# A change to a kernel

A Trainium2 kernel in Tile for eight cores. Each change is traced through the code before it is run; then its result is given, and at the end why.

## The inputs

From the reference program:

~~~python
D_MODEL = 1024
BATCH = 1
SEQ = 2048
DEPTH = 1
CHUNK = 64
Q_BLOCK = 2 * CHUNK
N_META = 16
HEAD_DIM = 64
SB_HEADS = 8
SB_WIDTH = SB_HEADS * HEAD_DIM
LRU_WIDTH = D_MODEL - SB_WIDTH
LRU_BLOCKS = 8
LRU_BLOCK_DIM = LRU_WIDTH // LRU_BLOCKS
LRU_C = 8.0
LRU_CONV = 4
D_FF = 2816
FFN_CONV = 3
IN_COLS = 3 * SB_WIDTH + 2 * LRU_WIDTH
EPS = 1e-6
kernel_name = "hymba_stickbreak_rglru_convffn"
_drawn_inputs = setup_float32
def setup_float32(seed: int = 0) -> dict:
    key = jax.random.key(0)
    ks = jax.random.split(key, 24)
    f32 = jnp.float32
    def nrm(k, shape, scale):
        return jax.random.normal(k, shape, f32) * scale
    a8 = jax.random.uniform(ks[12], (DEPTH, LRU_WIDTH), f32, 0.9, 0.999)
    a_base = a8 ** (1.0 / LRU_C)
    lru_lambda = jnp.log(a_base) - jnp.log1p(-a_base)
    return {
        "x": nrm(ks[0], (BATCH, SEQ, D_MODEL), 1.0),
        "meta_tokens": nrm(ks[1], (N_META, D_MODEL), 1.0),
        "norm1_g": 1.0 + nrm(ks[2], (DEPTH, D_MODEL), 0.01),
        "w_in": nrm(ks[3], (DEPTH, D_MODEL, IN_COLS), D_MODEL ** -0.5),
        "q_norm_g": 1.0 + nrm(ks[4], (DEPTH, HEAD_DIM), 0.01),
        "k_norm_g": 1.0 + nrm(ks[5], (DEPTH, HEAD_DIM), 0.01),
        "conv_w": nrm(ks[6], (DEPTH, LRU_CONV, LRU_WIDTH), LRU_CONV ** -0.5),
        "conv_b": nrm(ks[7], (DEPTH, LRU_WIDTH), 0.01),
        "w_rg_a": nrm(ks[8], (DEPTH, LRU_BLOCKS, LRU_BLOCK_DIM, LRU_BLOCK_DIM), LRU_BLOCK_DIM ** -0.5),
        "b_rg_a": nrm(ks[9], (DEPTH, LRU_WIDTH), 0.01),
        "w_rg_i": nrm(ks[10], (DEPTH, LRU_BLOCKS, LRU_BLOCK_DIM, LRU_BLOCK_DIM), LRU_BLOCK_DIM ** -0.5),
        "b_rg_i": nrm(ks[11], (DEPTH, LRU_WIDTH), 0.01),
        "lru_lambda": lru_lambda,
        "w_out": nrm(ks[13], (DEPTH, D_MODEL, D_MODEL), D_MODEL ** -0.5),
        "norm2_g": 1.0 + nrm(ks[14], (DEPTH, D_MODEL), 0.01),
        "w_ffn_in": nrm(ks[15], (DEPTH, D_MODEL, 2 * D_FF), D_MODEL ** -0.5),
        "ffn_conv_w": nrm(ks[16], (DEPTH, FFN_CONV, 2 * D_FF), FFN_CONV ** -0.5),
        "ffn_conv_b": nrm(ks[17], (DEPTH, 2 * D_FF), 0.01),
        "w_ffn_out": nrm(ks[18], (DEPTH, D_FF, D_MODEL), D_FF ** -0.5),
    }
def setup_float32(seed=0):
    import zlib
    import numpy as np
    out = dict(_drawn_inputs(seed))
    spreads = {}
    factors = {'norm1_g': 8.0,
     'q_norm_g': 51.186,
     'k_norm_g': 45.778,
     'b_rg_a': 47.665,
     'b_rg_i': 37.288,
     'norm2_g': 41.292,
     'ffn_conv_b': 40.565,
     'conv_b': 7.113}
    for name, (base, spread) in spreads.items():
        noise = np.random.default_rng([zlib.crc32(name.encode()), seed]).standard_normal(out[name].shape)
        drawn = base * np.exp(spread * noise) if base else spread * noise
        out[name] = __import__('jax').numpy.asarray(drawn.astype(out[name].dtype))
    for name, factor in factors.items():
        out[name] = (out[name] * factor).astype(out[name].dtype)
    return out
def setup_inputs():
    return {k: jnp.asarray(v).astype(jnp.bfloat16) for k, v in setup_float32(0).items()}
~~~

## The kernel

This version passes the check below. Parts that the changes do not touch are left out, as marked.

~~~python
import heapq
import concourse.bass as bass
import concourse.tile as tile
from concourse import mybir
F32 = mybir.dt.float32
BF = mybir.dt.bfloat16
AF = mybir.ActivationFunctionType
OP = mybir.AluOpType
RG = [list(range(8))]
EPS = 1e-6
ALL = ("core_a", "core_b", "hbm")
NB = 17
FIRST = 1040
NFF = 22
def input_shard_spec():
    return {
        "conv_w": (None, None, ALL),
        "conv_b": (None, ALL),
        "w_rg_a": (None, ALL, None, None),
        "b_rg_a": (None, ALL),
        "w_rg_i": (None, ALL, None, None),
        "b_rg_i": (None, ALL),
        "lru_lambda": (None, ALL),
# ... lines 24 to 28 left out
class Op:
    def __init__(self, eng, dur, fn, deps, prio, lat, acq, n):
        self.eng, self.dur, self.fn, self.prio, self.lat, self.acq, self.n = eng, dur, fn, prio, lat, acq, n
        self.deps = [d for d in deps if d is not None]
        self.succ = []
        self.rel = []
        self.tile = self.slot = None
        self.nrel = 0
# ... lines 37 to 44 stand in the diff
        for a in rel:
# ... lines 46 to 51 stand in the diff
    def run(self):
        for o in self.ops:
            o.left = len(o.deps)
            o.ready = 0.0
            for d in o.deps:
                d.succ.append(o)
        ev = []
        engs = {}
        cnt = [0]
        def push(t, kind, o):
            cnt[0] += 1
            heapq.heappush(ev, (t, cnt[0], kind, o))
        def avail(o, t):
# ... lines 65 to 72 stand in the diff
            for p in o.acq if isinstance(o.acq, (list, tuple)) else [o.acq]:
                if p.free:
                    o.slot = (p, p.free.pop(0))
                    o.tile = p.tiles[o.slot[1]]
                    return True
            return False
        for o in self.ops:
# ... lines 80 to 82 left out
        while ev:
            t = ev[0][0]
            while ev and ev[0][0] <= t + 1e-9:
                _, _, kind, o = heapq.heappop(ev)
                if kind == "avail":
                    avail(o, t)
                elif kind == "done":
                    for a in o.rel:
                        a.nrel -= 1
                        if a.nrel == 0:
                            a.slot[0].free.append(a.slot[1])
                    for s in o.succ:
                        s.left -= 1
                        s.ready = max(s.ready, t + (0.05 if s.eng == o.eng else self.X) + o.lat)
                        if s.left == 0:
                            push(max(t, s.ready), "avail", s)
            for e in engs.values():
                if e[0] > t + 1e-9 or not e[1]:
                    continue
# ... lines 102 to 109 stand in the diff
                        push(o.t1, "done", o)
                        push(o.t1, "wake", None)
                        break
                    skipped.append(x)
                for x in skipped:
                    heapq.heappush(e[1], x)
        stuck = [o for o in self.ops if o.eng is not None and o.t0 is None]
        assert not stuck, f"{len(stuck)} operations were never started"
        return order
def pe_t(cols):
    return cols / 1950.0 + 0.03
def act_t(n, psum=True, ptr=0):
    return n / 1200.0 + (0.051 if psum else 0.093) + 0.093 * ptr
# ... lines 123 to 129 stand in the diff
    V, S, G, PE, Q = nc.vector, nc.scalar, nc.gpsimd, nc.tensor, nc.sync
    x, meta, w_in = ins["x"], ins["meta_tokens"], ins["w_in"]
    pid = nc.partition_id()
    pools = []
    def pool(name, bufs=1, space=None):
        cm = tc.tile_pool(name=name, bufs=bufs, **({"space": space} if space else {}))
        p = cm.__enter__()
        pools.append(cm)
        return p
    cst = pool("cst")
    ar = pool("ar")
    off = [0]
    def arena(shape, dt, name, bufs=1):
        n = 1
        for v in shape[1:]:
            n *= v
        n = (n * (4 if dt == F32 else 2) + 31) // 32 * 32
        o = off[0]
        off[0] += n * bufs
        if bufs == 1:
            return lambda: ar.tile(shape, dt, name=name, tag=name, bufs=1, offset=o)
        return lambda: [ar.tile(shape, dt, name=f"{name}{i}", tag=f"{name}{i}", bufs=1, offset=o + i * n)
                        for i in range(bufs)]
    a_xT = arena([128, 8, NB * 128], BF, "xT")
    a_wg = arena([128, 8, 320], BF, "wg")
    a_par_r = arena([44, 5, 128], BF, "par_r")
    a_gq_b = arena([128, 2, 64], BF, "gq_b")
    a_g1r = arena([8, 128], BF, "g1r")
    a_st = arena([128, 8], F32, "st", 4)
    a_rr = arena([128, 3], F32, "rr", 4)
    a_jg = arena([128, 128], BF, "jg")
    a_jk = arena([128, 128], BF, "jk")
# ... lines 162 to 171 stand in the diff
    a_r2 = arena([128, 130], F32, "r2")
    a_A = arena([128, NFF, 128], BF, "A")
    a_t0, a_t1 = [arena([128, 128], F32, n, 4) for n in ("t0", "t1")]
    a_sg, a_ug = [arena([128, 128], F32, n, 3) for n in ("sg", "ug")]
    a_fo = arena([128, 1024], BF, "fo")
    a_w2 = arena([128, 1024], BF, "w2", 11)
    mmp = pool("mm", 1, bass.MemoryType.PSUM)
    mm = Slots([mmp.tile([128, 512], F32, name=f"mm{i}") for i in range(3)])
    zs = Slots([mmp.tile([128, 512], F32, name=f"z{i}") for i in range(2)])
    TPt = mmp.tile([128, 2, 512], BF, name="TPt")
    tps = Slots([TPt[:, i, 0:384] for i in range(2)])
    WTt = mmp.tile([128, 2, 4, 128], BF, name="WTt")
    wts = Slots([WTt[:, i] for i in range(2)])
    O4 = mmp.tile([128, 4, 64], F32, name="O4")
    os_ = Slots([O4[:, i, :] for i in range(4)])
# ... lines 187 to 192 stand in the diff
                    in_=w_in[0, :, bass.ds(pid * 64 + i * 512, 64)].rearrange("(k p) c -> p k c", p=128))
    V.memset(xT[:, :, 0:112], 0.0)
    Q.dma_start_transpose(out=xT[:, :, 112:128], in_=meta[:, :])
    for a, b in ((0, 256), (256, 512), (512, 1024), (1024, 1536), (1536, 2048)):
        Q.dma_start_transpose(out=xT[:, :, 128 + a:128 + b], in_=x[0, a:b, :])
    gq_b = a_gq_b()
    S.dma_start(out=gq_b[:, 0, :], in_=ins["q_norm_g"][0:1, :].to_broadcast([128, 64]))
    S.dma_start(out=gq_b[:, 1, :], in_=ins["k_norm_g"][0:1, :].to_broadcast([128, 64]))
    ident = cst.tile([128, 128], BF, name="ident")
    G.memset(ident[:], 1.0)
    G.affine_select(out=ident[:], in_=ident[:], compare_op=OP.is_equal, fill=0.0, base=0,
                    pattern=[[-1, 128]], channel_multiplier=1)
    maskneg = cst.tile([128, 128], BF, name="maskneg")
    G.memset(maskneg[:], 0.0)
    G.affine_select(out=maskneg[:], in_=maskneg[:], compare_op=OP.is_gt, fill=-1e30, base=0,
                    pattern=[[-1, 128]], channel_multiplier=1)
    onesb = cst.tile([128, 128], BF, name="onesb")
    V.memset(onesb[:], 1.0)
    mhalf = cst.tile([128, 3], F32, name="mhalf")
    V.memset(mhalf[:], -0.5)
    identm = cst.tile([128, 128], BF, name="identm")
    V.tensor_scalar(out=identm[:], in0=ident[:], scalar1=1.0 / 1024, scalar2=None, op0=OP.mult)
    epsb = cst.tile([128, 1], F32, name="epsb")
    V.memset(epsb[:], EPS)
    par_r = a_par_r()
    V.memset(par_r[:], 0.0)
    lp_b = cst.tile([128, 8], BF, name="lp_b")
    wa_b = cst.tile([128, 2, 128], BF, name="wa_b")
# ... lines 221 to 227 stand in the diff
    for t in range(3):
        Q.dma_start(out=par_r[:, t, :], in_=ins["ffn_conv_w"][0, t, :].rearrange("(k p) -> k p", p=128))
    Q.dma_start(out=par_r[:, 3, :], in_=ins["ffn_conv_b"][0, :].rearrange("(k p) -> k p", p=128))
    Q.dma_start(out=par_r[0:8, 4, :], in_=ins["norm2_g"][0, :].rearrange("(k p) -> k p", p=128))
    wo = cst.tile([128, 8, 1024], BF, name="wo")
    w1 = cst.tile([128, 8, 5632], BF, name="w1")
    pre = nc.dram_tensor("pre", [16, 2, 1024], BF)
    XH = cst.tile([128, 1024], BF, name="XH")
    XO = [cst.tile([128, 1024], BF, name=f"XO{h}") for h in range(2)]
    V.memset(XH[:], 0.0)
    Q.dma_start(out=pre[0, :, :], in_=meta[14:16, :])
    Q.dma_start(out=pre[1:16, :, :], in_=x[0].rearrange("(s p) d -> s p d", p=128)[0:15, 126:128, :])
    for hf in range(2):
        Q.dma_start(out=wo[hf * 64:hf * 64 + 64, :, :],
                    in_=ins["w_out"][0, hf * 512:hf * 512 + 512, :].rearrange("(r p) d -> p r d", p=64))
    for h in range(2):
        Q.dma_start(out=XH[2 * h:2 * h + 2, :], in_=pre[bass.ds(pid + 8 * h, 1), :, :].rearrange("o t d -> (o t) d"))
        Q.dma_start(out=XO[h][:], in_=x[0, bass.ds(pid * 128 + 1024 * h, 128), :])
    wf = ins["w_ffn_in"][0].rearrange("(k p) c -> p k c", p=128)
    for q in range(4):
# ... lines 248 to 253 stand in the diff
    V.tensor_copy(out=g1[:], in_=g1_ps)
    gqk = cst.tile([128, 64], F32, name="gqk")
    V.tensor_tensor(out=gqk[:], in0=gq_b[:, 0, :], in1=gq_b[:, 1, :], op=OP.mult)
    for k in range(8):
        V.tensor_scalar(out=wg[:, k, :], in0=wg[:, k, :], scalar1=g1[:, k:k + 1], scalar2=None, op0=OP.mult)
    T = cst.tile([128, 3, NB * 128], BF, name="T")
    VV = cst.tile([128, NB, 64], BF, name="VV")
    SB = [cst.tile([128, 8, 130], BF, name=f"SB{h}") for h in range(2)]
    RV = [cst.tile([128, 8, 130], BF, name=f"RV{h}") for h in range(2)]
    BBt = [cst.tile([128, 513], F32, name=f"BB{i}") for i in range(3)]
    for t in BBt:
        V.memset(t[:, 512:513], 1.0)
    BBs = Slots(BBt)
    Ps = Slots([cst.tile([128, 513], F32, name=f"P{i}") for i in range(4)])
    ws_ = Slots([cst.tile([128, 512], BF, name=f"wq{i}") for i in range(3)])
    wss = Slots([cst.tile([128, 4, 128], BF, name=f"wqs{i}") for i in range(3)])
    OBt = [cst.tile([128, 128], BF, name=f"OB{i}") for i in range(2)]
    for t in OBt:
        V.memset(t[:], 0.0)
# ... lines 273 to 282 stand in the diff
    for b in range(1, NB):
        T_x[b] = at((10, 10, 11, 11, 15, 15, 15, 15, 19, 19, 19, 19, 23, 23, 23, 23)[b - 1])
# ... lines 285 to 301 stand in the diff
                [o_pt], prio=180, rel=[o_pt])
    sts, rrs, pks, kns = [Slots(a()) for a in (a_st, a_rr, a_pk, a_kn)]
    jg, jk = a_jg(), a_jk()
    done_T, done_V = {}, {}
    def stage_a(b):
        p = 100 + b
        bs = slice(b * 128, b * 128 + 128)
        def f_mm():
            gr = mmo.tile
            for k in range(8):
                PE.matmul(gr[:, 0:128], lhsT=xT[:, k, bs], rhs=xT[:, k, bs], start=(k == 0), stop=(k == 7))
            for k in range(8):
                PE.matmul(gr[:, 128:448], lhsT=xT[:, k, bs], rhs=wg[:, k, :], start=(k == 0), stop=(k == 7))
        mmo = add("PE", pe_t(3584), f_mm, [T_W, T_x[b]], prio=p, acq=mm)
        def pp(a, e):
            return mmo.tile[:, 128 + a:128 + e]
        so = add("DVE", dve_t(128), lambda: V.scalar_tensor_tensor(
            out=jg[:], in0=mmo.tile[:, 0:128], scalar=1.0, in1=identm[:], op0=OP.mult, op1=OP.mult,
            accum_out=so.tile[:, 0:1]), [mmo], prio=p, acq=sts)
        so2 = add("DVE", 0.07, lambda: V.tensor_scalar(out=so.tile[:, 4:5], in0=so.tile[:, 0:1], scalar1=EPS,
                                                       scalar2=None, op0=OP.add), [so], prio=p)
        def f_sq():
            S.activation(out=jk[:, 0:64], in_=pp(0, 64), func=AF.Square, scale=0.125, accum_out=so.tile[:, 1:2])
            S.activation(out=jk[:, 64:128], in_=pp(64, 128), func=AF.Square, scale=0.125,
                         accum_out=so.tile[:, 2:3])
        sq = add("ACT", 0.4, f_sq, [so], prio=p)
        s3 = add("DVE", 0.07, lambda: V.scalar_tensor_tensor(
            out=so.tile[:, 5:7], in0=so.tile[:, 4:5].to_broadcast([128, 2]), scalar=EPS, in1=so.tile[:, 1:3],
            op0=OP.mult, op1=OP.add), [so2, sq], prio=p)
        rr = add("POOL", 0.85, lambda: G.tensor_tensor(out=rr.tile[:], in0=so.tile[:, 4:7], in1=mhalf[:], op=OP.pow),
                 [s3], prio=p, acq=rrs, rel=[so])
        kn = add("DVE", dve_t(64) + 0.06, lambda: V.scalar_tensor_tensor(
            out=kn.tile[:], in0=pp(64, 128), scalar=rr.tile[:, 2:3], in1=gqk[:], op0=OP.mult, op1=OP.mult),
            [rr], prio=p, acq=kns)
        kh = add("DVE", 0.1, lambda: V.tensor_copy(out=kh.tile[:, 0, :], in_=kn.tile[:]), [kn], prio=p, acq=pks)
        kl = add("POOL", 0.28, lambda: G.tensor_tensor(out=kh.tile[:, 1, :], in0=kn.tile[:], in1=kh.tile[:, 0, :],
                                                       op=OP.subtract), [kh], prio=p, rel=[kn])
        qo = add("ACT", 0.5, lambda: [
            S.activation(out=kh.tile[:, 2:4, :], in_=pp(0, 64).unsqueeze(1).to_broadcast([128, 2, 64]),
                         func=AF.Copy, scale=rr.tile[:, 1:2]),
            S.activation(out=kh.tile[:, 4:6, :], in_=pp(192, 320), func=AF.Copy, scale=rr.tile[:, 0:1])],
            [rr, kh], prio=p)
        vo = add("DVE", dve_t(64) + 0.06, lambda: V.tensor_scalar(
            out=VV[:, b, :], in0=pp(128, 192), scalar1=rr.tile[:, 0:1], scalar2=None, op0=OP.mult), [rr], prio=p)
        fin = add(None, 0.0, None, [qo, vo], rel=[mmo, rr])
# ... lines 347 to 355 stand in the diff
    def attention(j, p):
        chunks = []
        hi = j
        while hi >= 0:
            lo = max(0, hi - 3)
            chunks.append((lo, hi))
            hi = lo - 1
        prev = {"sc": None, "av": None, "o": None}
        for lo, hi in chunks:
            chunk(j, lo, hi, p, prev)
        o, av = prev["o"], prev["av"]
        ob = add("DVE", dve_t(64), lambda: V.tensor_copy(out=ob.tile[:, 0:64], in_=o.tile), [av], prio=p, acq=OBs,
                 rel=[o])
        ot = add("PE", pe_t(128), lambda: PE.transpose(ot.tile[:, 0:128], ob.tile[:], ident[:]), [ob], prio=p, acq=tps,
                 rel=[ob])
        def f_sb():
            if j > 0:
                V.tensor_copy(out=SB[(j - 1) // 8][0:64, (j - 1) % 8, 2:130], in_=ot.tile[0:64, 0:128])
# ... lines 374 to 379 stand in the diff
    def chunk(j, lo, hi, p, prev):
        nb = hi - lo + 1
        c0, c1 = lo * 128, (hi + 1) * 128
        s0 = 112 if (lo == 0 and j > 0) else c0
        n = c1 - s0
        f0 = 512 - n
        diag = hi == j
        def f_qk():
            z = qk.tile
            PE.matmul(z[:, 0:nb * 128], lhsT=T[:, 1, j * 128:j * 128 + 128], rhs=T[:, 0, c0:c1], start=True,
                      stop=not diag)
            if diag:
                PE.matmul(z[:, (nb - 1) * 128:nb * 128], lhsT=ident[:], rhs=maskneg[:], start=False, stop=True)
        qk = add("PE", pe_t(nb * 128 + (128 if diag else 0)), f_qk, [done_T[b] for b in range(lo, hi + 1)] + [done_T[j], last.get("qk")],
                 prio=p, acq=zs)
        sg = add("ACT", act_t(n), lambda: S.activation(out=sg.tile[:, f0:512], in_=qk.tile[:, s0 - c0:c1 - c0],
                                                       func=AF.Sigmoid, scale=-0.125), [qk, last.get("sg")], prio=p, acq=BBs, rel=[qk])
        psc = prev["sc"]
        def f_sc():
            B, P = sg.tile, so.tile
            V.tensor_tensor_scan(out=P[:, f0:513][:, ::-1], data0=B[:, f0:513][:, ::-1], data1=B[:, f0:513][:, ::-1],
                                 initial=(1.0 if psc is None else psc.tile[:, psc.f0:psc.f0 + 1]),
                                 op0=OP.mult, op1=OP.bypass)
# ... lines 403 to 418 stand in the diff
            o = prev["o"].tile
            for i in reversed(range(nb)):
                PE.matmul(o, lhsT=cp.tile[:, i, :], rhs=VV[:, lo + i, :], start=(lo + i == j), stop=(lo + i == 0))
        av = add("PE", pe_t(nb * 64), f_av, [cp, prev["av"]] + [done_V[b] for b in range(lo, hi + 1)], prio=p,
                 acq=os_ if first else None, rel=[cp])
        if first:
# ... lines 425 to 503 stand in the diff
        return add("ACT", act_t(n, True, 1), lambda: S.activation(out=dst[:, c0:c0 + n], in_=gp.tile[:, 0:n],
                                                                  func=AF.Sigmoid, bias=lp[:, 5 + i:6 + i]), [gp],
                   prio=p, rel=[gp])
    cms = {}
    def f_enter(key, so):
        cm = tc.collective(replica_groups=RG, shared_outs=[so], sems=1)
        cms[key] = (cm, cm.__enter__())
    def f_send(key, dst, src, **kw):
        cm, cc = cms[key]
        (recv,) = cc.sems
        inc = cc.remote_dma_broadcast_einops(dst, src, remote_sem=recv, **kw)
        cc.wait_inc(recv, inc, acquire=[dst])
        cm.__exit__(None, None, None)
    EV = [nc.dram_tensor(f"EV{h}", [8, 128, 1024], BF) for h in range(2)]
    def ffn_tiles():
        d = {}
        d["hT"], d["hb"], d["sq"], d["hn"], d["r2"], d["A"], d["fo"] = a_hT(), a_hb(), a_sq(), a_hn(), a_r2(), a_A(), a_fo()
        for k, f in (("t0", a_t0), ("t1", a_t1), ("sg", a_sg), ("ug", a_ug), ("w2", a_w2)):
            d[k] = Slots(f())
        return d
    def ffn(h, p, arr, banks, D, prev):
        hT, hb, sq, hn, r2, A, fo = [D[k] for k in ("hT", "hb", "sq", "hn", "r2", "A", "fo")]
        sqs, hns, hbs = [], [], []
        def m_op(m):
            ms = slice(m * 128, (m + 1) * 128)
            def f():
                ps = o.tile
                for r in range(8):
                    if r == 7:
                        PE.matmul(ps[:, 0:2], lhsT=XH[:, ms], rhs=ident[:, 2 * h:2 * h + 2], start=False, stop=False)
                        PE.matmul(ps[:, 2:130], lhsT=XO[h][:, ms], rhs=ident[:], start=False, stop=False)
                    PE.matmul(ps[:, 0:130], lhsT=wo[:, r, ms], rhs=RV[h][:, r, :], start=(r == 0), stop=(r == 7))
            o = add("PE", pe_t(1200), f, [arr, T_wo], prio=p, acq=banks)
            cp = add("DVE", dve_t(130), lambda: V.tensor_copy(out=hT[:, m, :], in_=o.tile[:, 0:130]), [o] + prev["in"],
# ... lines 538 to 540 left out
            b = add("POOL", 0.3, lambda: G.tensor_copy(out=hb[:, m, :], in_=hT[:, m, :]), [cp] + prev["out"], prio=p)
# ... lines 542 to 546 left out
        ss = add("PE", pe_t(1040), lambda: [PE.matmul(ss.tile[:, 0:130], lhsT=onesb[:], rhs=sq[:, m, :], start=(m == 0),
                                                      stop=(m == 7)) for m in range(8)], sqs, prio=p, acq=banks)
        q1 = add("ACT", act_t(130) + 2.6, lambda: S.activation(out=r2[:], in_=ss.tile[:, 0:130], func=AF.Sqrt,
                                                               scale=1.0 / 1024, bias=epsb[:]), [ss], prio=p - 500,
                 rel=[ss])
        q2 = add("DVE", 1.2, lambda: V.reciprocal(out=r2[:], in_=r2[:]), [q1], prio=p - 500)
        hn_o = [add("DVE", dve_t(130) + 0.06, lambda m=m: V.scalar_tensor_tensor(
            out=hn[:, m, :], in0=hT[:, m, :], scalar=par[:, 4, m:m + 1], in1=r2[:], op0=OP.mult, op1=OP.mult),
            [q2, o_par] + prev["in"], prio=p) for m in range(8)]
        w2o, A_o, in_ops = [], [], []
        def w2_op(i):
            o = add("SP", 0.75, lambda: Q.dma_start(out=o.tile[:], in_=ins["w_ffn_out"][0, i * 128:(i + 1) * 128, :]),
                    [arr if h == 0 else prev["w2go"]], prio=p + i, lat=2.3, acq=D["w2"])
            w2o.append(o)
        for i in range(NFF):
            w2_op(i)
        def cv_op(i, s):
            ch = s * NFF + i
            w1c = T_w1[0 if i < 6 else 1 if i < 11 else 2 if i < 16 else 3]
            o = add("PE", pe_t(1040), lambda: [PE.matmul(o.tile[:, 0:130], lhsT=w1[:, k, ch * 128:(ch + 1) * 128],
                                                         rhs=hn[:, k, :], start=(k == 0), stop=(k == 7))
                                               for k in range(8)], hn_o + [w1c], prio=p + 20 + i, acq=banks)
            in_ops.append(o)
            t0 = add("ACT", act_t(128, True, 2), lambda: S.activation(
                out=t0.tile[:], in_=o.tile[:, 2:130], func=AF.Identity, scale=par[:, 2, ch:ch + 1],
                bias=par[:, 3, ch:ch + 1]), [o], prio=p + 20 + i, acq=D["t0"])
            def f1():
                V.scalar_tensor_tensor(out=t0.tile[:], in0=o.tile[:, 1:129], scalar=par[:, 1, ch:ch + 1], in1=t0.tile[:],
                                       op0=OP.mult, op1=OP.add)
                V.scalar_tensor_tensor(out=t1.tile[:], in0=o.tile[:, 0:128], scalar=par[:, 0, ch:ch + 1], in1=t0.tile[:],
                                       op0=OP.mult, op1=OP.add)
            t1 = add("DVE", 0.44, f1, [t0], prio=p + 20 + i, acq=D["t1"], rel=[o, t0])
            return t1
        def pair(i):
            u, g = cv_op(i, 0), cv_op(i, 1)
            s = add("ACT", act_t(128, False), lambda: S.activation(out=s.tile[:], in_=g.tile[:], func=AF.Sigmoid), [g],
                    prio=p + 20 + i, acq=D["sg"])
# ... lines 584 to 591 stand in the diff
        res = []
        def out_i(i, d, po):
            ds_ = slice(d * 512, d * 512 + 512)
            def f():
                ps = po[0].tile
                PE.matmul(ps[:], lhsT=A[:, i, :], rhs=w2o[i].tile[:, ds_], start=(i == 0), stop=(i == NFF - 1))
                if i == 0:
                    for m in range(4):
                        PE.matmul(ps[:, m * 128:(m + 1) * 128], lhsT=hb[:, d * 4 + m, 2:130], rhs=ident[:],
                                  start=False, stop=False)
            o = add("PE", pe_t(512 + (512 if i == 0 else 0)), f, [A_o[i], w2o[i], po[-1] if po else None] + hbs
                    + (in_ops[-4:] if i == 0 else []),
                    prio=p + 60 + i, acq=banks if i == 0 else None, rel=[w2o[i]])
            po.append(o)
# ... lines 606 to 609 left out
        outs_ = [o for po in pos for o in po]
        for d in range(2):
            res.append(add("ACT", act_t(512), lambda d=d: S.copy(out=fo[:, d * 512:(d + 1) * 512], in_=pos[d][0].tile[:]),
                           [pos[d][-1]] + prev["sent"], prio=p + 90, rel=[pos[d][0]]))
        en = add("POOL", 0.3, lambda: f_enter(f"o{h}", EV[h][:, :, :]), [arr if h == 0 else prev["ev"], hn_o[-1]]
                 + prev["arr1"], prio=p - 600)
        sd = add("POOL", 0.5, lambda: f_send(f"o{h}", EV[h][:, :, :], fo[:], repeat="R p f -> S R p f"), res + [en],
                 prio=p - 600, lat=9.0)
# ... lines 618 to 624 stand in the diff
        attention(j, 200 + 10 * j)
    lru(150)
    en0 = add("POOL", 0.3, lambda: f_enter("x0", RV[0][:]), [done_T[12]], prio=0)
    sd0 = add("POOL", 0.5, lambda: f_send("x0", RV[0][:], SB[0][:], rearrange="R p S c -> S p R c"), sb_done[0] + [en0],
              prio=0, lat=3.5)
    arr0 = add(None, 0, None, [sd0])
    for j in range(9, NB):
        attention(j, 200 + 10 * j)
    en1 = add("POOL", 0.3, lambda: f_enter("x1", RV[1][:]), [arr0], prio=0, lat=3.0)
    sd1 = add("POOL", 0.5, lambda: f_send("x1", RV[1][:], SB[1][:], rearrange="R p S c -> S p R c"), sb_done[1] + [en1],
              prio=0, lat=3.5)
# ... lines 636 to 642 stand in the diff
            if o.fn is not None:
                o.fn()
    for cm in reversed(pools):
        cm.__exit__(None, None, None)
~~~

## The check

Each version is built for the chip and then run in the instruction-level simulator with its race detector on. The run must end, and the outputs must be finite and agree with the reference within bounds. A version can fail by a data race, a semaphore race, a deadlock, NaN or inf, wrong values, a read of memory that it has not written, or a refusal by the build. The simulator fills memory that was never written with NaN and refuses most reads of bytes that still belong to an earlier tile. Tile gives a tile its slot at its first write; tiles of one tag take their slots in the order in which the code first writes them, while other ready work may be reordered; a deadlock over slots is found when the kernel is built.

## Change 1, to the kernel above

~~~diff
--- before.py
+++ after.py
@@ -37,8 +37,11 @@
         self.t0 = self.t1 = None
 class Sched:
     X = 0.11
+    BIAS = 1.0
+    WAIT = 1.2
     def __init__(self):
         self.ops = []
+        self.marks = {}
     def add(self, eng, dur, fn, deps=(), prio=0, lat=0.0, acq=None, rel=()):
         o = Op(eng, dur, fn, deps, prio, lat, acq, len(self.ops))
         self.ops.append(o)
@@ -46,6 +49,10 @@
             if a is not None:
                 a.nrel += 1
                 o.rel.append(a)
+        return o
+    def flex(self, durs, fn, *args, **kw):
+        o = self.add("*", durs, None, *args, **kw)
+        o.fn = lambda: fn(o.eng)
         return o
     def at(self, t):
         return self.add(None, t, None)
@@ -65,8 +72,21 @@
             if o.eng is None:
                 push(t + o.dur, "done", o)
                 return
-            engs.setdefault(o.eng, [0.0, []])
-            heapq.heappush(engs[o.eng][1], (o.prio, o.n, o))
+            for i, e in enumerate(o.dur if isinstance(o.dur, dict) else (o.eng,)):
+                engs.setdefault(e, [0.0, [], e])
+                heapq.heappush(engs[e][1], (o.prio, o.n, o))
+        def backlog(o, e, t):
+            if not isinstance(o.dur, dict):
+                return True
+            first = next(iter(o.dur))
+            if e[2] == first:
+                return True
+            f = engs[first]
+            w = max(0.0, f[0] - t)
+            for _, _, q in f[1]:
+                if q is not o and q.t0 is None and (q.prio, q.n) < (o.prio, o.n):
+                    w += q.dur if not isinstance(q.dur, dict) else q.dur[first]
+            return w + o.dur[first] > self.BIAS * o.dur[e[2]] + self.WAIT
         def take(o):
             if o.acq is None:
                 return True
@@ -102,8 +122,12 @@
                 skipped = []
                 while e[1]:
                     x = heapq.heappop(e[1])
-                    if take(x[2]):
-                        o = x[2]
+                    o = x[2]
+                    if o.t0 is not None:
+                        continue
+                    if backlog(o, e, t) and take(o):
+                        if isinstance(o.dur, dict):
+                            o.eng, o.dur = e[2], o.dur[e[2]]
                         o.t0, o.t1 = t, t + o.dur
                         e[0] = o.t1
                         order.append(o)
@@ -123,7 +147,7 @@
 def dve_t(n, c=1.0):
     return n * c / 960.0 + 0.07
 def pool_t(n):
-    return n * 2.0 / 1200.0 + 0.18
+    return n * 2.56 / 1200.0 + 0.13
 def kernel(tc, ins, outs):
     nc = tc.nc
     out = outs[0]
@@ -162,10 +186,8 @@
     a_pk = arena([128, 6, 64], BF, "pk", 4)
     a_kn = arena([128, 64], F32, "kn", 4)
     off[0] = 0
-    a_XR = arena([128, 3 + FIRST], BF, "XR")
-    a_YG = arena([128, FIRST], BF, "YG")
-    a_xc, a_r, a_ii, a_a, a_th = [arena([128, FIRST], F32, n) for n in ("xc", "r", "ii", "a", "th")]
-    a_xcb = arena([128, FIRST], BF, "xcb")
+    a_r, a_a, a_th, a_u = [arena([128, FIRST], F32, n) for n in ("r", "a", "th", "u")]
+    a_xcb, a_ii, a_b, a_yb, a_gy, a_h = [arena([128, FIRST], BF, n) for n in ("xcb", "ii", "b", "yb", "gy", "h")]
     off[0] = 0
     a_hT = arena([128, 8, 130], F32, "hT")
     a_hb, a_sq, a_hn = [arena([128, 8, 130], BF, n) for n in ("hb", "sq", "hn")]
@@ -187,6 +209,10 @@
     wg = a_wg()
     xT = a_xT()
     g1r = a_g1r()
+    lam = cst.tile([128, 1], BF, name="lam")
+    with nc.allow_non_contiguous_dma(reason="small per-channel parameters"):
+        for hf in range(2):
+            Q.dma_start(out=lam[64 * hf:64 * hf + 64, :], in_=ins["lru_lambda"][0:1, :].rearrange("o c -> c o"))
     S.dma_start(out=g1r[:], in_=ins["norm1_g"][0, :].rearrange("(k p) -> k p", p=128))
     for i in range(5):
         S.dma_start(out=wg[:, :, i * 64:(i + 1) * 64],
@@ -221,7 +247,7 @@
     V.memset(wa_b[:], 0.0)
     with nc.allow_non_contiguous_dma(reason="small per-channel parameters"):
         S.dma_start(out=lp_b[0:64, 0:4], in_=ins["conv_w"][0].rearrange("t c -> c t"))
-        for n, nm in enumerate(("conv_b", "b_rg_a", "b_rg_i", "lru_lambda")):
+        for n, nm in enumerate(("conv_b", "b_rg_a", "b_rg_i")):
             S.dma_start(out=lp_b[0:64, 4 + n:5 + n], in_=ins[nm][0:1, :].rearrange("o c -> c o"))
         for n, nm in enumerate(("w_rg_a", "w_rg_i")):
             S.dma_start(out=wa_b[0:64, n, 0:64], in_=ins[nm][0, 0])
@@ -248,6 +274,12 @@
         c0, c1 = (0, 768, 1408, 2048)[q], (768, 1408, 2048, 2816)[q]
         for s in range(2):
             Q.dma_start(out=w1[:, :, s * 2816 + c0:s * 2816 + c1], in_=wf[:, :, s * 2816 + c0:s * 2816 + c1])
+    sp8 = cst.tile([128, 2], F32, name="sp8")
+    S.activation(out=sp8[:, 0:1], in_=lam[:], func=AF.Softplus, scale=-1.0)
+    S.activation(out=sp8[:, 1:2], in_=sp8[:, 0:1], func=AF.Copy, scale=-8.0)
+    S.activation(out=sp8[:, 0:1], in_=sp8[:, 0:1], func=AF.Copy, scale=8.0)
+    warm = cst.tile([128, 1], F32, name="warm")
+    S.activation(out=warm[:], in_=sp8[:, 0:1], func=AF.Sigmoid)
     g1_ps = TPt[:, 0, 0:8]
     PE.transpose(g1_ps, g1r[:], ident[0:8, 0:8])
     g1 = cst.tile([128, 8], F32, name="g1")
@@ -273,10 +305,16 @@
     OBs = Slots(OBt)
     par = cst.tile([128, 5, 44], F32, name="par")
     lp = cst.tile([128, 8], F32, name="lp")
-    sp8 = cst.tile([128, 2], F32, name="sp8")
-    dcv = cst.tile([128, 4, 128], BF, name="dcv")
+    dcv = cst.tile([128, 2, 4, 128], BF, name="dcv")
+    dsh = cst.tile([128, 2, 128], BF, name="dsh")
     sc = Sched()
-    add, at = sc.add, sc.at
+    ENG = {"DVE": V, "POOL": G}
+    def copy(e, o, i):
+        if e == "ACT":
+            S.copy(out=o, in_=i)
+        else:
+            ENG[e].tensor_copy(out=o, in_=i)
+    add, at, flex = sc.add, sc.at, sc.flex
     T_W = at(10.0)
     T_P = at(16.0)
     T_x = {0: T_W}
@@ -285,17 +323,18 @@
     T_w1 = [at(38.0 + 9 * q) for q in range(4)]
     T_wo = at(32.0)
     def f_lp():
-        V.tensor_copy(out=lp_b[64:128, :], in_=lp_b[0:64, :])
+        V.tensor_copy(out=lp_b[64:128, 0:7], in_=lp_b[0:64, 0:7])
         V.tensor_copy(out=wa_b[64:128, :, 64:128], in_=wa_b[0:64, :, 0:64])
-        V.tensor_copy(out=lp[:], in_=lp_b[:])
-        for k in range(4):
-            V.tensor_scalar(out=dcv[:, k, :], in0=ident[:], scalar1=lp[:, k:k + 1], scalar2=None, op0=OP.mult)
-    o_lp = add("DVE", 0.9, f_lp, [T_P], prio=180)
-    def f_sp():
-        S.activation(out=sp8[:, 0:1], in_=lp[:, 7:8], func=AF.Softplus, scale=-1.0)
-        S.activation(out=sp8[:, 1:2], in_=sp8[:, 0:1], func=AF.Copy, scale=-8.0)
-        S.activation(out=sp8[:, 0:1], in_=sp8[:, 0:1], func=AF.Copy, scale=8.0)
-    o_sp = add("ACT", 3.0, f_sp, [o_lp], prio=50)
+        V.tensor_copy(out=lp[:, 0:7], in_=lp_b[:, 0:7])
+        V.memset(dcv[:], 0.0)
+        V.memset(dsh[:], 0.0)
+        for q in range(2):
+            for k in range(4):
+                V.tensor_scalar(out=dcv[0:64, q, k, 64 * q:64 * q + 64], in0=ident[0:64, 0:64], scalar1=lp[0:64, k:k + 1],
+                                scalar2=None, op0=OP.mult)
+            V.tensor_copy(out=dsh[64:128, q, 64 * q:64 * q + 64], in_=ident[64:128, 64:128])
+    o_lp = add("DVE", 2.0, f_lp, [T_P], prio=180)
+    o_sp = None
     o_pt = add("PE", 0.3, lambda: [PE.transpose(o_pt.tile[:, 44 * t:44 * t + 44], par_r[:, t, :], ident[0:44, 0:44])
                                    for t in range(5)], [T_P], prio=180, acq=tps)
     o_par = add("DVE", 0.3, lambda: V.tensor_copy(out=par[:], in_=o_pt.tile[:, 0:220].rearrange("p (t c) -> p t c", t=5)),
@@ -347,9 +386,8 @@
         tp = add("PE", pe_t(384), lambda: [PE.transpose(tp.tile[:, i * 128:i * 128 + 128],
                                                         kh.tile[:, 2 * i:2 * i + 2, :], ident[:]) for i in range(3)],
                  [kl, qo], prio=p, acq=tps, rel=[kh])
-        done_T[b] = add("ACT", act_t(384), lambda: S.copy(out=T[:, :, bs],
-                                                          in_=tp.tile.rearrange("p (i c) -> p i c", i=3)),
-                        [tp], prio=p, rel=[tp])
+        done_T[b] = flex({"ACT": act_t(384), "DVE": dve_t(384)},
+                         lambda e: copy(e, T[:, :, bs], tp.tile.rearrange("p (i c) -> p i c", i=3)), [tp], prio=p, rel=[tp])
         done_V[b] = vo
     sb_done = [[], []]
     last = {}
@@ -374,6 +412,7 @@
             if j < 16:
                 V.tensor_copy(out=SB[j // 8][0:64, j % 8, 0:2], in_=ot.tile[0:64, 126:128])
         sb = add("DVE", 0.3, f_sb, [ot], prio=p, rel=[ot])
+        sc.marks[f"att{j}"] = sb
         if j <= 8:
             sb_done[0].append(sb)
         sb_done[1].append(sb)
@@ -403,16 +442,17 @@
         so = add("DVE", dve_t(n, 2) + 0.04, f_sc, [sg, psc, last.get("so")], prio=p, acq=Ps, rel=[sg, psc])
         so.f0 = f0
         last.update(qk=qk, sg=sg, so=so)
-        def f_df():
+        def f_df(e):
             w = df.tile
             if s0 != c0:
-                V.memset(w[:, 0:112], 0.0)
-            G.tensor_tensor(out=w[:, s0 - c0:c1 - c0], in0=so.tile[:, f0 + 1:513], in1=so.tile[:, f0:512],
+                ENG[e].memset(w[:, 0:112], 0.0)
+            ENG[e].tensor_tensor(out=w[:, s0 - c0:c1 - c0], in0=so.tile[:, f0 + 1:513], in1=so.tile[:, f0:512],
                             op=OP.subtract)
-        df = add("POOL", pool_t(n), f_df, [so], prio=p, acq=ws_, rel=[so])
+        df = flex({"POOL": pool_t(n) + 0.05, "DVE": dve_t(n) + 0.05}, f_df, [so], prio=p, acq=ws_, rel=[so])
         tr = add("PE", pe_t(nb * 128), lambda: [PE.transpose(tr.tile[:, i, :], df.tile[:, i * 128:(i + 1) * 128], ident[:])
                                                 for i in range(nb)], [df], prio=p, acq=wts, rel=[df])
-        cp = add("ACT", act_t(nb * 128), lambda: S.copy(out=cp.tile[:, 0:nb, :], in_=tr.tile[:, 0:nb, :]), [tr], prio=p,
+        cp = flex({"ACT": act_t(nb * 128), "DVE": dve_t(nb * 128)},
+                  lambda e: copy(e, cp.tile[:, 0:nb, :], tr.tile[:, 0:nb, :]), [tr], prio=p,
                  acq=wss, rel=[tr])
         first = prev["o"] is None
         def f_av():
@@ -425,79 +465,83 @@
             prev["o"] = av
         prev["av"], prev["sc"] = av, so
     def lru(p):
-        XR, YG, xc, r, ii, a, th, xcb = [f() for f in (a_XR, a_YG, a_xc, a_r, a_ii, a_a, a_th, a_xcb)]
-        def f_sh():
-            G.dma_start(out=XR[0:64, :], in_=T[0:64, 2, 109:1152])
-            G.dma_start(out=XR[64:128, 0:1027], in_=T[0:64, 2, 1149:2176])
-            G.dma_start(out=YG[0:64, :], in_=T[64:128, 2, 112:1152])
-            G.dma_start(out=YG[64:128, 0:1024], in_=T[64:128, 2, 1152:2176])
-        ms = add("DVE", 0.2, lambda: [V.memset(XR[64:128, 1027:1043], 0.0), V.memset(YG[64:128, 1024:1040], 0.0)],
-                 [done_T[b] for b in range(NB)], prio=p)
-        sh = add("POOL", 4.0, f_sh, [ms], prio=p, lat=2.2)
-        gts = []
+        yb, u, r, a, th, b, ii, xcb, gy, h = [f() for f in (a_yb, a_u, a_r, a_a, a_th, a_b, a_ii, a_xcb, a_gy, a_h)]
+        dT = [done_T[b_] for b_ in range(NB)]
+        gts, ys, us = [], [], []
         for c0, c1 in ((0, 512), (512, 1024), (1024, FIRST)):
-            gts += lru_chunk(c0, c1, p, sh, XR, xc, xcb, r, ii)
+            g, y, uu = lru_chunk(c0, c1, p, dT, xcb, r, ii, yb, u)
+            gts += g
+            ys.append(y)
+            us.append(uu)
         def f_exp():
+            S.activation(out=th[:], in_=r[:], func=AF.Tanh, scale=sp8[:, 0:1])
             S.activation(out=a[:], in_=r[:], func=AF.Exp, scale=sp8[:, 1:2])
-            S.activation(out=th[:], in_=r[:], func=AF.Tanh, scale=sp8[:, 0:1])
         ex = add("ACT", 2 * act_t(FIRST, False, 1) + 1.3, f_exp, gts + [o_sp], prio=p - 100)
-        a2 = add("POOL", pool_t(FIRST), lambda: G.tensor_tensor(out=r[:], in0=a[:], in1=a[:], op=OP.mult), [ex], prio=p)
+        a2 = flex({"POOL": pool_t(FIRST), "DVE": dve_t(FIRST)}, lambda e: ENG[e].tensor_tensor(
+            out=r[:], in0=a[:], in1=a[:], op=OP.mult), [ex], prio=p - 100)
         b2 = add("DVE", dve_t(FIRST), lambda: V.scalar_tensor_tensor(out=th[:], in0=r[:], scalar=1.0, in1=th[:],
-                                                                     op0=OP.add, op1=OP.mult), [a2], prio=p)
-        sq = add("ACT", act_t(FIRST, False) + 2.6, lambda: S.activation(out=th[:], in_=th[:], func=AF.Sqrt), [b2],
+                                                                     op0=OP.add, op1=OP.mult), [a2], prio=p - 100)
+        sq = add("ACT", act_t(FIRST, False) + 2.6, lambda: S.activation(out=b[:], in_=th[:], func=AF.Sqrt), [b2],
                  prio=p - 100)
-        ix = add("POOL", pool_t(FIRST), lambda: G.tensor_tensor(out=ii[:], in0=ii[:], in1=xc[:], op=OP.mult),
-                 gts, prio=p)
-        ib = add("POOL", pool_t(FIRST), lambda: G.tensor_tensor(out=ii[:], in0=ii[:], in1=th[:], op=OP.mult),
-                 [ix, sq], prio=p)
-        h = r
+        ix = flex({"POOL": pool_t(FIRST), "DVE": dve_t(FIRST, 0.5)}, lambda e: ENG[e].tensor_tensor(
+            out=ii[:], in0=ii[:], in1=xcb[:], op=OP.mult), gts, prio=p)
+        ib = add("DVE", dve_t(FIRST, 0.5), lambda: V.tensor_tensor(out=ii[:], in0=ii[:], in1=b[:], op=OP.mult),
+                 [ix, sq], prio=p - 100)
         s1 = add("DVE", dve_t(FIRST, 2), lambda: V.tensor_tensor_scan(
             out=h[0:64, :], data0=a[0:64, :], data1=ii[0:64, :], initial=0.0, op0=OP.mult, op1=OP.add),
-            [ib, b2], prio=p)
-        hin = cst.tile([128, 1], F32, name="hin")
-        hc = add("DVE", 0.07, lambda: V.tensor_copy(out=hin[64:128, :], in_=h[0:64, FIRST - 1:FIRST]), [s1], prio=p)
+            [ib], prio=p - 100)
+        g2 = add("DVE", dve_t(FIRST), lambda: V.scalar_tensor_tensor(out=u[:], in0=u[:], scalar=1.0 / 0.044715,
+                                                                     in1=yb[:], op0=OP.add, op1=OP.mult), ys + us, prio=p)
+        g4 = add("ACT", act_t(FIRST, False), lambda: S.activation(out=gy[:], in_=u[:], func=AF.Sigmoid,
+                                                                  scale=1.5957691216057308 * 0.044715), [g2], prio=p)
+        g5 = flex({"POOL": pool_t(FIRST), "DVE": dve_t(FIRST, 0.5)}, lambda e: ENG[e].tensor_tensor(
+            out=gy[:], in0=gy[:], in1=yb[:], op=OP.mult), [g4], prio=p)
+        def f_s0():
+            V.tensor_tensor(out=SB[0][64:128, :, 2:130], in0=gy[0:64, 16:1040].rearrange("p (s c) -> p s c", c=128),
+                            in1=h[0:64, 16:1040].rearrange("p (s c) -> p s c", c=128), op=OP.mult)
+            V.tensor_tensor(out=SB[0][64:128, 0, 0:2], in0=gy[0:64, 14:16], in1=h[0:64, 14:16], op=OP.mult)
+            V.tensor_copy(out=SB[0][64:128, 1:8, 0:2], in_=SB[0][64:128, 0:7, 128:130])
+        sb_done[0].append(add("DVE", dve_t(1024, 0.5) + 0.2, f_s0, [g5, s1], prio=p - 100))
+        sc.marks.update(ex=ex, b2=b2, sq=sq, s1=s1, g5=g5, s0=sb_done[0][-1])
+        hin = cst.tile([128, 1], BF, name="hin")
+        hc = add("DVE", 0.07, lambda: V.tensor_copy(out=hin[64:128, :], in_=h[0:64, FIRST - 1:FIRST]), [s1],
+                 prio=p + 100)
         s2 = add("DVE", dve_t(FIRST, 2), lambda: V.tensor_tensor_scan(
             out=h[64:128, :], data0=a[64:128, :], data1=ii[64:128, :], initial=hin[64:128, :], op0=OP.mult,
-            op1=OP.add), [hc], prio=p)
-        y2 = xc
-        g1 = add("POOL", pool_t(FIRST), lambda: G.tensor_tensor(out=y2[:], in0=YG[:], in1=YG[:], op=OP.mult), [ix, sh],
-                 prio=p)
-        g2 = add("ACT", act_t(FIRST, False), lambda: S.activation(out=y2[:], in_=y2[:], func=AF.Copy, scale=0.044715,
-                                                                  bias=1.0), [g1], prio=p)
-        g3 = add("POOL", pool_t(FIRST), lambda: G.tensor_tensor(out=y2[:], in0=y2[:], in1=YG[:], op=OP.mult), [g2],
-                 prio=p)
-        g4 = add("ACT", act_t(FIRST, False), lambda: S.activation(out=y2[:], in_=y2[:], func=AF.Sigmoid,
-                                                                  scale=1.5957691216057308), [g3], prio=p)
-        g5 = add("POOL", pool_t(FIRST), lambda: G.tensor_tensor(out=y2[:], in0=y2[:], in1=YG[:], op=OP.mult), [g4],
-                 prio=p)
-        ol = xcb
-        o0 = add("DVE", dve_t(FIRST), lambda: V.tensor_tensor(out=ol[:], in0=y2[:], in1=h[:], op=OP.mult), [g5, s2],
-                 prio=p)
-        def f_s0():
-            V.tensor_copy(out=SB[0][64:128, :, 2:130], in_=ol[0:64, 16:1040].rearrange("p (s c) -> p s c", c=128))
-            V.tensor_copy(out=SB[0][64:128, :, 0:2],
-                          in_=ol[0:64, 14:1038].rearrange("p (s c) -> p s c", c=128)[:, :, 0:2])
+            op1=OP.add), [hc], prio=p + 100)
         def f_s1():
-            V.tensor_copy(out=SB[1][64:128, :, 2:130], in_=ol[64:128, 0:1024].rearrange("p (s c) -> p s c", c=128))
-            V.tensor_copy(out=SB[1][64:128, 1:8, 0:2],
-                          in_=ol[64:128, 126:126 + 896].rearrange("p (s c) -> p s c", c=128)[:, :, 0:2])
-            V.tensor_copy(out=SB[1][64:128, 0, 0:2], in_=ol[0:64, 1038:1040])
-        sb_done[0].append(add("DVE", dve_t(1024, 0.5) + 0.1, f_s0, [o0], prio=p))
-        sb_done[1].append(add("DVE", dve_t(1024, 0.5) + 0.2, f_s1, [o0], prio=p + 300))
-    def lru_chunk(c0, c1, p, sh, XR, xc, xcb, r, ii):
+            V.tensor_tensor(out=SB[1][64:128, :, 2:130], in0=gy[64:128, 0:1024].rearrange("p (s c) -> p s c", c=128),
+                            in1=h[64:128, 0:1024].rearrange("p (s c) -> p s c", c=128), op=OP.mult)
+            V.tensor_copy(out=SB[1][64:128, 1:8, 0:2], in_=SB[1][64:128, 0:7, 128:130])
+            V.tensor_copy(out=SB[1][64:128, 0, 0:2], in_=SB[0][64:128, 7, 128:130])
+        s1d = add("DVE", dve_t(1024, 0.5) + 0.2, f_s1, [s2, g5, sb_done[0][-1]], prio=p + 100)
+        sb_done[1].append(s1d)
+        return s1d
+    def lru_chunk(c0, c1, p, dT, xcb, r, ii, yb, u):
         n = c1 - c0
+        nh = 2 if c0 < 1024 else 1
         def f_cv():
-            for k in range(4):
-                PE.matmul(cv.tile[:, 0:n], lhsT=dcv[:, k, :], rhs=XR[:, c0 + k:c1 + k], start=(k == 0), stop=(k == 3))
-        cv = add("PE", pe_t(4 * n), f_cv, [sh, o_lp], prio=p, acq=mm)
-        c1o = add("DVE", dve_t(n), lambda: V.tensor_scalar(out=xcb[:, c0:c1], in0=cv.tile[:, 0:n], scalar1=lp[:, 4:5],
-                                                           scalar2=None, op0=OP.add), [cv], prio=p)
-        c2o = add("ACT", act_t(n, True, 1), lambda: S.activation(out=xc[:, c0:c1], in_=cv.tile[:, 0:n], func=AF.Identity,
-                                                                 bias=lp[:, 4:5]), [c1o], prio=p, rel=[cv])
+            for q in range(nh):
+                for k in range(4):
+                    PE.matmul(cv.tile[:, 0:n], lhsT=dcv[:, q, k, :],
+                              rhs=T[:, 2, 109 + 1040 * q + c0 + k:109 + 1040 * q + c1 + k],
+                              start=(q == 0 and k == 0), stop=(q == nh - 1 and k == 3))
+        cv = add("PE", pe_t(4 * nh * n), f_cv, dT + [o_lp], prio=p, acq=mm)
+        c1o = add("ACT", act_t(n, True, 1), lambda: S.activation(
+            out=xcb[:, c0:c1], in_=cv.tile[:, 0:n], func=AF.Identity, bias=lp[:, 4:5]), [cv], prio=p, rel=[cv])
         res = []
         for i, dst in ((0, r), (1, ii)):
             res.append(lru_gate(i, dst, c0, n, p, c1o, xcb))
-        return res + [c2o]
+        yo = add("PE", pe_t(nh * n), lambda: [PE.matmul(
+            yo.tile[:, 0:n], lhsT=dsh[:, q, :], rhs=T[:, 2, 112 + 1040 * q + c0:112 + 1040 * q + c1], start=(q == 0),
+            stop=(q == nh - 1)) for q in range(nh)], dT + [o_lp], prio=p + 10, acq=mm)
+        y1 = flex({"ACT": act_t(n), "DVE": dve_t(n)}, lambda e: copy(e, yb[:, c0:c1], yo.tile[:, 0:n]), [yo],
+                  prio=p + 10)
+        u1 = add("ACT", act_t(n), lambda: S.activation(out=u[:, c0:c1], in_=yo.tile[:, 0:n], func=AF.Square), [yo],
+                 prio=p + 10)
+        add(None, 0, None, [y1, u1], rel=[yo])
+        sc.marks.setdefault("cv", cv)
+        return res, y1, u1
     def lru_gate(i, dst, c0, n, p, c1o, xcb):
         gp = add("PE", pe_t(n), lambda: PE.matmul(gp.tile[:, 0:n], lhsT=wa_b[:, i, :], rhs=xcb[:, c0:c0 + n], start=True,
                                                   stop=True), [c1o], prio=p, acq=mm)
@@ -584,8 +628,8 @@
             m = add("POOL", pool_t(128), lambda: G.tensor_tensor(out=m.tile[:], in0=u.tile[:], in1=g.tile[:],
                                                                  op=OP.mult), [u, g], prio=p + 20 + i, acq=D["ug"])
             add(None, 0, None, [m, s], rel=[u, g])
-            A_o.append(add("POOL", pool_t(128), lambda: G.tensor_tensor(out=A[:, i, :], in0=m.tile[:], in1=s.tile[:],
-                                                                        op=OP.mult), [m, s] + prev["out"],
+            A_o.append(flex({"POOL": pool_t(128), "DVE": dve_t(128)}, lambda e: ENG[e].tensor_tensor(
+                out=A[:, i, :], in0=m.tile[:], in1=s.tile[:], op=OP.mult), [m, s] + prev["out"],
                            prio=p + 20 + i, rel=[m, s]))
         for i in range(NFF):
             pair(i)
@@ -618,7 +662,7 @@
         ev = add(None, 0, None, [sd])
         add("SP", 0.6, lambda: Q.dma_start(out=out[0, 1024 * h:1024 * h + 1024, :].rearrange("(s p) d -> s p d", p=128),
                                            in_=EV[h][:, :, :]), [ev], prio=p + 99)
-        return {"in": in_ops, "out": outs_, "w2go": outs_[-1], "ev": ev, "sent": [ev], "arr1": []}
+        return {"in": in_ops, "out": outs_, "w2go": outs_[-1], "ev": ev, "sent": [ev], "arr1": [], "sd": sd}
     for b in range(NB):
         stage_a(b)
     for j in range(9):
@@ -636,7 +680,8 @@
     arr1 = add(None, 0, None, [sd1])
     D = ffn_tiles()
     st = ffn(0, 1000, arr0, mm, D, {"in": [], "out": [], "sent": [], "arr1": [arr1]})
-    ffn(1, 2000, arr1, [mm, zs], D, st)
+    st1 = ffn(1, 2000, arr1, [mm, zs], D, st)
+    sc.marks.update({"A8": done_T[8], "A16": done_T[16], "x0": sd0, "x1": sd1, "o0": st["sd"], "o1": st1["sd"]})
     order = sc.run()
     with tc.manual_schedule():
         for o in order:
~~~

### Trace

1. Hunks in order.
 - `Sched`: `marks`, `flex`, `backlog`; `avail` pushes an op onto several engine heaps; the pick loop drops started ops.
 - `pool_t`: a cost constant.
 - LRU arena: r, a, th, u in F32; xcb, ii, b, yb, gy, h in BF. XR, YG and xc go.
 - `lam` DMA; `sp8` moves ahead of the schedule, where `warm` is new; column 7 of `lp_b` goes unused.
 - `dcv` becomes [128,2,4,128]; `dsh` is new.
 - `done_T`, `df`, `cp`, A, a2, ix, g5 and y1 become flexible.
 - `lru` and `lru_chunk` are rewritten to read T by matmul.
 - The rest are marks.

2. Scheduler. `engs.setdefault(e, [0.0, [], e])` puts one flex op on two heaps. Can it run twice? The first engine sets `o.t0`, and the other meets `if o.t0 is not None: continue`. Can no engine take it? `if e[2] == first: return True` means the first engine always accepts it. In `backlog`, a started q is skipped by `q.t0 is None`, and an unstarted dict q in that heap has the key `first`. `o.eng, o.dur` become plain before `o.t0, o.t1 = t, t + o.dur`. `o.fn = lambda: fn(o.eng)` is called at emission, after the choice. Slot release goes by `o.rel`, which does not depend on the engine.

3. Engine legality. `done_T`, `cp` and y1 read PSUM and choose ACT or DVE only, and both may read PSUM at any dtype. Ops that may choose POOL (`df`, a2, ix, g5, A) have SBUF operands: P, r, a, ii, xcb, gy, yb, m, s. `ENG[e].memset(w[:, 0:112], 0.0)` is legal on either. y1 on DVE and u1 on ACT can be ready together on one bank, which the Trainium skill's PSUM page calls a collision whether the accesses read or write. Tile orders any same-bank pair of two engines within one tile, and y1 and u1 both read `yo.tile`, so this closes. The same ordering covers TPt, whose two 1 KiB slots share one bank.

4. Conv by matmul. Old XR was T[0:64,2,109:1152] and T[0:64,2,1149:2176]. New rhs starts at 109+1040q+c0+k, and 109+1040=1149, which agrees. Chunk 0, q=0, k=0 reads 109:621. Chunk 512, q=1, k=3 reads 1664:2176, the exact end of T. Chunk 1024 has nh=1: q=0, k=3 reads 1136:1152, in bounds. Output rows 64:128 are then zero from the zero columns of `dcv[:,0]`. These are tail columns 1024:1040, and `f_s1` reads only 0:1024. Start is (q=0,k=0), stop is the last, one bank of 512 fp32. `V.memset(dcv[:], 0.0)` fills the unwritten blocks, so no NaN enters the product; `dT` covers all 17 blocks.

5. Gate branch. `dsh[64:128, q, 64q:64q+64]` moves T rows 64:128 to rows 64q. q=1 starts at 112+1040=1152, and the second chunk ends at 1152+1024=2176. The third uses q=0 only, 1136:1152. This matches old YG.

6. Algebra. u = y², then (u + 1/0.044715)·y, then sigmoid at 1.5957691·0.044715: the argument is 1.5957691(y + 0.044715y³), as before. `f_exp` swaps tanh and exp, and both still read r before a2 overwrites it. b takes the sqrt; ii·xcb·b feeds the scan.

7. Is BF for h, ii, b, hin damaging? The scan writes BF, but the Vector engine computes in FP32 and a [P,1] operand may be bf16, by the Trainium skill's VectorE page. The result was cast to BF in SB already. A few roundings of about 2⁻⁹ are added, which is small. The Trainium skill does not say whether a builder check objects to a BF scan output.

8. Parameters. `lam` is written in both halves before Softplus reads it. `sp8[:, 1:2]` is made from column 0 before column 0 is scaled. `lp[:, 0:7]` copies columns all written: 0:4, 4, 5, 6. `o_sp = None` is filtered in `Op`. Nothing reads `warm`.

9. Halo. Old SB[0] took ol[14+128s]. New copies SB[0][s-1,128:130], tokens 16+128(s-1)+126 = 14+128s. SB[1][.,0,0:2] takes SB[0][.,7,128:130], tokens 1038:1040. `s1d` lists `sb_done[0][-1]`, which is s0. Input pairs gy and h start in the same quadrant.

10. SBUF bytes. cst: ident, maskneg, onesb, identm 1024; mhalf, epsb, lp_b 96; wa_b 512; wo 16384; w1 90112; XH, XO 6144; g1 32; gqk 256; T 13056; VV 2176; SB, RV 8320; BB 6240; P 8320; wq, wqs 6144; OB 512; par 896; lp, sp8 64; dcv 2048; dsh 512; lam, warm, hin 96. Sum 162944. Arena maximum is the FFN layout: 4160+6240+544+5632+4096+3072+2048+22528 = 48320. The LRU layout is 4·4160+6·2080 = 29120, the first layout 46592. Total 211264 against about 212,800: it fits by about 1,500.

11. Arena overlap below. xT holds 0:34816 and LRU 0:29120, so LRU lies only over xT. Its first writes (xcb, yb, u) follow `dT`, after every xT read.

12. Arena overlap above. gy is 24960:27040 and h 27040:29120; w2 slot 0 is 25792:27840 and slot 1 reaches 29888. Can w2 be emitted before `f_s1` reads gy and h? `w2_op` depends on arr0, and `f_s1` is not in `sb_done[0]`; the returned `s1d` is unused at `lru(150)`. So only simulated time separates them. If w2 came first, its slot would wait on a later read: a stall, or a deadlock if that read in turn waits on w2.

13. Times. After s0 ends, arr0 readies w2 no earlier than about 0.11+0.5+0.11+3.5+0.11 = 4.3 µs, plus any POOL wait. On DVE, hc, s2 (2.24) and `f_s1` have priority 250, ahead of attention 6 to 16. With no interloper `f_s1` starts near 2.4 µs. With a full 1.18 µs scan slipped into both 0.05 µs gaps it starts near 4.7. Only that extreme loses, and only if s0 is the last entry of `sb_done[0]`; attention 6 to 8, at lower priority, tend to finish later. The old `f_s1` had priority 450, a weaker place. So the order very likely holds, though no dependency proves it.

14. Weighing. Indices, operands, space and scheduler logic all close. The riskiest new access is `f_s1` reading gy and h under the coming w2 slots, closed in practice by priority `p + 100` against the 3.5 µs latency of `sd0`. A deadlock there is the main alternative, and a builder refusal of the BF scan is second. The forecast is a pass.

Verdict before the run: it passes the check (chance of passing: 75 in 100).

### Result

The version passed the check.

## Why change 1 passed

A near version read memory that it had not written, or went out of bounds:

~~~text
concourse.bass_interp.WorkerFailure: Worker process crashed during simulation: 1 (exit code 1), 2 (exit code 1), 3 (exit code 1), 4 (exit code 1), 5 (exit code 1), 6 (exit code 1), 7 (exit code 1), 8 (exit code 1)
Worker 1 raised RuntimeError: Attempt to read data for sbuf tensor lp_b_158 (id: 18) accessed memory that's partially uninitialized
(The other workers' errors are in this exception's `raised`, and on stderr.)
~~~

From that version to this one (the hunks that bear on the fault; 7 others are left out):

~~~diff
--- before.py
+++ after.py
@@ -311,5 +326,5 @@
         V.tensor_copy(out=lp_b[64:128, 0:7], in_=lp_b[0:64, 0:7])
         V.tensor_copy(out=wa_b[64:128, :, 64:128], in_=wa_b[0:64, :, 0:64])
-        V.tensor_copy(out=lp[:], in_=lp_b[:])
+        V.tensor_copy(out=lp[:, 0:7], in_=lp_b[:, 0:7])
         V.memset(dcv[:], 0.0)
         V.memset(dsh[:], 0.0)
~~~

The change was most easily broken at the parameter column it retires. `lru_lambda` leaves the loop over `("conv_b", "b_rg_a", "b_rg_i")`, so DMAs now fill only `lp_b[0:64, 0:4]` and `lp_b[0:64, 4 + n:5 + n]` for n = 0, 1, 2: columns 0 to 6. No printed line clears `lp_b`, whose tile keeps 8 columns. `f_lp` copies `lp_b[0:64, 0:7]` to the upper half, then `V.tensor_copy(out=lp[:, 0:7], in_=lp_b[:, 0:7])`. Column 7 is therefore never read. Later readers of `lp` stop at column 6: `lp[0:64, k:k + 1]`, `lp[:, 4:5]` and `lp[:, 5 + i:6 + i]` with i at most 1. Lambda comes from `lam`, whose two halves are both loaded.

The near version had `V.tensor_copy(out=lp[:], in_=lp_b[:])`, a read of all 8 columns. Its message names `lp_b_158` as "partially uninitialized", which matches column 7. Its 7 other differing hunks are not printed; they are left out as not bearing on the fault. Before the change the full copy was protected by the fourth load, `lru_lambda` into column 7. The deciding rule comes from the check and the message: a `tensor_copy`'s read of never-written bytes is refused, even if the value is unused.

On a chip. No chip run of this version is shown, and a pass in the simulator leaves that open.

The trace in hindsight. The forecast was right. Step 8 decided it: "`lp[:, 0:7]` copies columns all written: 0:4, 4, 5, 6" concerns exactly the line on which the printed hunk of the near version differs. No step in it fails. The recounts agree: 162944 + 48320 = 211264 bytes, about 1,500 under about 212,800; rhs ends at 2176; the halo token is 1038.

The pass settles step 7's doubt about a builder refusal of the BF scan output, and step 10's narrow space sum. Step 13 rested on modelled times and a guess that attention 6 to 8 finishes after `s0`. The pass shows that no deadlock occurred; the order in which `w2` and `f_s1` were emitted is not printed, so what step 12 says of the reversed order stays untested.

To carry over. When a load is removed from a packed parameter tile, list the columns still written and check that every later copy's slice, whole-tile copies included, stays inside them.
